# A change to a kernel

A Trainium2 kernel in Tile. Each change is traced through the code before it is run; then its result is given, and at the end why.

## The inputs

From the reference program:

~~~python
D_MODEL = 1024
BATCH = 1
SEQ = 128
DEPTH = 1
DEC_BATCH = 1
DEC_SEQ = 512
PAST_LEN = 128
GRID_W = 64
D_HYENA = 1024
N_HEADS = 16
HEAD_DIM = 64
D_ATTN = N_HEADS * HEAD_DIM
WIN_ROWS_MAX = 8
WIN_COLS = 16
FILTER_EMB = 33
FILTER_BANDS = (FILTER_EMB - 1) // 2
FILTER_HIDDEN = 64
DECAY_TARGET = 1e-2
FAST_DECAY_PCT = 0.3
SLOW_DECAY_PCT = 1.5
MIN_DECAY = math.log(DECAY_TARGET) / SLOW_DECAY_PCT
MAX_DECAY = math.log(DECAY_TARGET) / FAST_DECAY_PCT
DECAY_SHIFT = 0.05
LN_EPS = 1e-5
ALPHA = (2.0 * DEPTH) ** 0.25
BETA = (8.0 * DEPTH) ** -0.25
D_IN = 4 * D_HYENA + 4 * D_ATTN + 2 * D_MODEL
NEG_INF = -1e30
kernel_name = "hyena_natten_gated_deepnorm_step"
_drawn_inputs = setup_inputs
def setup_inputs(seed: int = 0) -> dict:
    key = jax.random.key(seed)
    ks = jax.random.split(key, 24)
    def nrm(k, shape, s):
        return jax.random.normal(k, shape, jnp.float32) * s
    return {
        "x_prompt": nrm(ks[0], (BATCH, SEQ, D_MODEL), 1.0),
        "x_sample": nrm(ks[1], (DEC_BATCH, DEC_SEQ, D_MODEL), 1.0),
        "c": nrm(ks[2], (DEC_BATCH, D_MODEL), 1.0),
        "cache_k": nrm(ks[3], (DEC_BATCH, DEPTH, PAST_LEN, N_HEADS, HEAD_DIM), 1.0),
        "cache_v": nrm(ks[4], (DEC_BATCH, DEPTH, PAST_LEN, N_HEADS, HEAD_DIM), 1.0),
        "c_ctx": nrm(ks[5], (D_MODEL,), 1.0),
        "w_ada": nrm(ks[6], (DEPTH, D_MODEL, 3 * D_MODEL), 0.5 * D_MODEL ** -0.5),
        "b_ada": nrm(ks[7], (DEPTH, 3 * D_MODEL), 0.02),
        "w_in": nrm(ks[8], (DEPTH, D_MODEL, D_IN), D_MODEL ** -0.5),
        "conv_w": nrm(ks[9], (DEPTH, 3, 3 * D_HYENA), 0.5),
        "conv_b": nrm(ks[10], (DEPTH, 3 * D_HYENA), 0.02),
        "filt_w1": nrm(ks[11], (DEPTH, FILTER_EMB, FILTER_HIDDEN), FILTER_EMB ** -0.5),
        "filt_b1": nrm(ks[12], (DEPTH, FILTER_HIDDEN), 0.1),
        "filt_w2": nrm(ks[13], (DEPTH, FILTER_HIDDEN, FILTER_HIDDEN), FILTER_HIDDEN ** -0.5),
        "filt_b2": nrm(ks[14], (DEPTH, FILTER_HIDDEN), 0.1),
        "filt_w3": nrm(ks[15], (DEPTH, FILTER_HIDDEN, 2 * D_HYENA), 0.1 * FILTER_HIDDEN ** -0.5),
        "filt_freq": 1.0 + nrm(ks[16], (DEPTH, 2, FILTER_HIDDEN), 0.1),
        "hyena_d": nrm(ks[17], (DEPTH, D_HYENA), 0.5),
        "rpb": nrm(ks[18], (DEPTH, N_HEADS, 2 * WIN_ROWS_MAX - 1, 2 * WIN_COLS - 1), 0.1),
        "w_bh": nrm(ks[19], (DEPTH, D_HYENA, D_MODEL), BETA * D_HYENA ** -0.5),
        "w_ba": nrm(ks[20], (DEPTH, D_ATTN, D_MODEL), BETA * D_ATTN ** -0.5),
        "w_out": nrm(ks[21], (DEPTH, D_MODEL, D_MODEL), BETA * D_MODEL ** -0.5),
        "ln_g": 1.0 + nrm(ks[22], (DEPTH, D_MODEL), 0.01),
        "ln_b": nrm(ks[23], (DEPTH, D_MODEL), 0.01),
    }
def setup_inputs(seed=0):
    import zlib
    import numpy as np
    out = dict(_drawn_inputs(seed))
    spreads = {}
    factors = {'c': 2.863,
     'cache_k': 8.0,
     'cache_v': 8.0,
     'conv_w': 3.017,
     'conv_b': 8.0,
     'filt_w1': 4.364,
     'filt_b1': 8.0,
     'filt_w2': 4.569,
     'filt_b2': 8.0,
     'filt_w3': 4.2,
     'filt_freq': 8.0,
     'hyena_d': 4.01,
     'rpb': 8.0,
     'w_bh': 3.058,
     'w_ba': 4.928,
     'w_out': 2.879,
     'ln_g': 5.65,
     'ln_b': 5.817}
    for name, (base, spread) in spreads.items():
        noise = np.random.default_rng([zlib.crc32(name.encode()), seed]).standard_normal(out[name].shape)
        drawn = base * np.exp(spread * noise) if base else spread * noise
        out[name] = __import__('jax').numpy.asarray(drawn.astype(out[name].dtype))
    for name, factor in factors.items():
        out[name] = (out[name] * factor).astype(out[name].dtype)
    return out
~~~

## The kernel

This version passes the check below. Parts that the changes do not touch are left out, as marked.

~~~python
# ... lines 1 to 3 stand in the diff
import concourse.bass as bass
import concourse.tile as tile
from concourse import mybir
from concourse._compat import with_exitstack
F32 = mybir.dt.float32
F32R = mybir.dt.float32r
AF = mybir.ActivationFunctionType
ALU = mybir.AluOpType
PSUM = bass.MemoryType.PSUM
D = 1024
LP = 128
LS = 512
NK = 8
NT = 640
HALF = 320
PC = 0
SC = 128
B7, B01 = slice(128, 192), slice(192, 320)
GAP = SC + 1
NG = LP + 1 + LS
# ... lines 24 to 26 left out
BIG = 1e30
T_Q, T_K, T_V, T_GA, T_MH, T_MA, T_BH, T_BA, T_WO = 32, 40, 48, 56, 64, 72, 80, 88, 96
PACKS = (
    (("cc", 16), ("bss", 16), ("sel", 2)),
    (("fs1", 2), ("fs2", 2), ("fw1", 64), ("fw2", 128)),
    (("convw", 96), ("hyd", 8), ("ident", 128)),
)
KP = slice(768, 896)
# ... lines 35 to 37 left out
def tile_hyena_natten_step(ctx: ExitStack, tc: tile.TileContext, a, o):
    nc = tc.nc
    P = 128
    def f(ap):
        return ap.bitcast(F32)
    def fr(ap):
        return ap.bitcast(F32R)
    def two(t):
        return t.rearrange("p (a b) -> p a b", a=2)
    pinned = [True]
    last = []
    def load_to(dst, src):
        ins = nc.sync.dma_start(dst, src)
        last[:] = [ins]
        if pinned[0]:
            tc.keep_in_program_order(ins)
    def weave(main, side, n_main, n_side):
        done, taken = 0, 0
        for _ in main:
            done += 1
            while taken * n_main < done * n_side:
                if next(side, StopIteration) is StopIteration:
                    break
                taken += 1
        for _ in side:
            pass
    def now(gen):
        while True:
            try:
                next(gen)
            except StopIteration as end:
                return end.value
    left, right = ctx.enter_context(ExitStack()), ctx.enter_context(ExitStack())
    const = left.enter_context(tc.tile_pool(name="const", bufs=1))
    wp = left.enter_context(tc.tile_pool(name="wp", bufs=2))
    yhp = left.enter_context(tc.tile_pool(name="yhp", bufs=1))
    hp = right.enter_context(tc.tile_pool(name="hp", bufs=1, side="right"))
    ps_mm = ctx.enter_context(tc.tile_pool(name="ps_mm", bufs=2, space=PSUM))
    ps_ax = ctx.enter_context(tc.tile_pool(name="ps_ax", bufs=4, space=PSUM))
    def aux(name):
        return ps_ax.tile([P, 512], F32, tag="aux", name=name)
    def split(dst_h, dst_l, src, eng=None):
        hi = nc.scalar.activation(dst_h, src, AF.Copy)
        return hi, (eng or nc.vector).tensor_tensor(dst_l, src, f(dst_h), op=ALU.subtract)
# ... lines 82 to 87 stand in the diff
        c0 = 0
        for name, n in PACKS[i]:
            out[name] = pack[:, c0 : c0 + n]
            c0 += n
    load_pack(0)
    cc, sel = out["cc"], out["sel"]
    bss = const.tile([P, 2, NK], F32, tag="bss", name="bss")
    hH = hp.tile([P, NK, NT], F32R, tag="hH", name="hH")
    hL = hp.tile([P, NK, NT], F32R, tag="hL", name="hL")
    st = const.tile([P, NK, 32], F32, tag="st", name="st")
    early, raws, banks = {}, {}, {}
    def wraw(i):
        raws[i] = wp.tile([P, 1024], F32, tag="raw", name=f"raw{i}")
        load_to(raws[i][:], a["wall"][i])
    def wtile(i, eng=None, dst=None, width=P):
        if i in early:
            return early.pop(i)
        if i not in raws:
            wraw(i)
        if dst is None:
            wh = wp.tile([P, 1024], F32R, tag="wh", name=f"wh{i}")
            wl = wp.tile([P, 1024], F32R, tag="wl", bufs=3, name=f"wl{i}")
            dst = [wh[:]], [wl[:]]
        raw, n = raws.pop(i), 1024 // len(dst[0])
        if eng == "dma":
            (wh,), (wl,) = dst
            nc.scalar.activation(wl, raw[:], AF.Copy, scale=-1.0)
            nc.gpsimd.dma_start(wl, a["wall"][i], accum_op=ALU.add)
            nc.scalar.activation(wh, raw[:], AF.Copy)
        else:
            for j, (wh, wl) in enumerate(zip(*dst)):
                split(wh, wl, raw[:, n * j : n * j + n], eng)
        return [[w[c // n][:, c % n : c % n + width] for c in range(0, 1024, width)] for w in dst]
    def mm3(out, lh, ll, rh, rl, start=True, stop=True):
        nc.tensor.matmul(out, lh, rh, start=start, stop=False, skip_group_check=True)
        nc.tensor.matmul(out, lh, rl, start=False, stop=False, skip_group_check=True)
        nc.tensor.matmul(out, ll, rh, start=False, stop=stop, skip_group_check=True)
    def bank(i, ps_pair=None):
        if ps_pair:
            return (*ps_pair, None)
        both = ps_mm.tile([P, 2, 512], F32, tag="mm", name=f"mm{i}")
        return both[:, 0], both[:, 1], both
    def accumulate(ps, w, k, xh, xl, lead=(0, 1, 2)):
# ... lines 131 to 138 left out
    def proj(i, xh=None, xl=None, eng=None):
        if i in banks:
            return banks.pop(i)
        w = wtile(i, eng)
        ps = bank(i)
        for k in range(NK):
            accumulate(ps, w, k, xh[k] if xh else hH[:, k], xl[k] if xl else hL[:, k])
            if k < NK - 1:
                yield
        return ps
# ... lines 149 to 154 left out
    def temp(tag, name, bufs=1):
# ... lines 156 to 163 left out
        ps = [aux(f"ps_f{n}{hf}") for hf in range(2)]
# ... lines 165 to 198 left out
    def prologue():
# ... lines 200 to 213 left out
        def begin(i, dst=None, ps_pair=None):
            early[i] = wtile(i, dst=dst)
            banks[i] = bank(i, ps_pair)
        def step(n):
            for _ in range(n):
                next(filt, None)
# ... lines 220 to 287 left out
    def dft_consts():
        raw = out["dft"]
# ... lines 290 to 293 left out
        for nd, src in ((ndH, dftH), (ndL, dftL)):
# ... lines 295 to 307 left out
    def filter_spectrum(q):
# ... lines 309 to 325 left out
        def src(cls):
# ... lines 327 to 382 left out
    for i in range(2):
# ... lines 384 to 387 left out
        zss.append(zs)
# ... lines 389 to 392 left out
    def gapped_product(y, x):
        nc.vector.tensor_tensor(y[:, :LP], y[:, :LP], x[:, :LP], op=ALU.mult)
        xs, yb = by_row(x[:, GAP:NG]), y[:, SC : SC + LS]
        for b0, n, src in ((0, 1, xs[:, :, 7:8]), (1, 7, xs[:, :, 0:7])):
            ys = from_blocks(yb[:, 64 * b0 : 64 * (b0 + n)], n)
            nc.vector.tensor_tensor(ys, ys, src, op=ALU.mult)
    def conv_tile(i, dst):
        lo, hi, _ = yield from proj(i, eng="dma")
# ... lines 401 to 403 left out
        nc.scalar.activation(zs[:, 1 : 1 + LP], lo[:, :LP], AF.Copy)
        nat = by_row(zs[:, GAP + 1 : NG + 1])
        nc.scalar.activation(nat[:, :, 7:8], from_blocks(lo[:, B7], 1), AF.Copy)
        nc.scalar.activation(nat[:, :, 0:2], from_blocks(lo[:, B01], 2), AF.Copy)
        nc.scalar.activation(nat[:, :, 2:7], from_blocks(hi[:, :HALF], 5), AF.Copy)
        d = dst[:, :NG]
        nc.scalar.activation(d, zs[:, 1 : 1 + NG], AF.Identity, scale=convw[:, i, 1:2], bias=convw[:, i, 3:4])
        for c in (0, 2):
            nc.vector.scalar_tensor_tensor(d, zs[:, c : c + NG], convw[:, i, c : c + 1], d, op0=ALU.mult, op1=ALU.add)
    def gate_tile(i, dst, eng=None):
        ps = (yield from proj(i, eng=eng))[2]
        nc.scalar.activation(two(dst), ps[:, :, :HALF], AF.Tanh, scale=0.5)
        nc.vector.scalar_tensor_tensor(two(dst), two(dst), 1.0, ps[:, :, :HALF], op0=ALU.add, op1=ALU.mult)
    def quarter_head(q):
        us = []
        out[f"u{q}"] = us
        for i in range(2):
            n = 2 * q + i
            u = hw.tile([P, NG + 1], F32, tag="u", bufs=4, name=f"u{n}")
            x1 = hwa.tile([P, NG + 1], F32, tag="cv", bufs=2, name=f"x1_{n}")
            yield from conv_tile(n, u)
            yield
            yield from conv_tile(8 + n, x1)
            nc.vector.tensor_tensor(u[:, :NG], u[:, :NG], x1[:, :NG], op=ALU.mult)
            us.append(u)
            yield
    half_done = set()
# ... lines 431 to 436 stand in the diff
        for i in range(2):
            n = 2 * q + i
            x0 = hwa.tile([P, NG + 1], F32, tag="cv", bufs=2, name=f"x0_{n}")
            yield from conv_tile(16 + n, x0)
            yield
            yh[n] = row(yhp, "yh", f"yh{n}")
            yield from gate_tile(24 + n, yh[n][:], "dma")
            gapped_product(yh[n], x0)
            gate_conv(n)
            yield
    def long_conv(q):
        us, F, ident = out[f"u{q}"], out[f"F{q}"], out["ident"]
        def src(cls):
            ps = aux(f"ut{q}_{cls}")
            for i in range(2):
                s = us[i][:, GAP + cls : NG : 4] if cls < 4 else us[i][:, :LP]
                nc.tensor.transpose(ps[:, i * P : i * P + P], s, ident)
            uh = hw.tile([P, 256], F32R, tag="uhl", bufs=4, name=f"uh{q}_{cls}")
            ul = hw.tile([P, 256], F32R, tag="uhl", bufs=4, name=f"ul{q}_{cls}")
            split(uh[:], ul[:], ps[:, :256])
# ... lines 457 to 461 left out
        for g in range(2):
            srcs = [src(2 * g), src(2 * g + 1)]
# ... lines 464 to 468 left out
            if g == 0:
                nc.scalar.activation(e[:, 0:2], two(pc[:]), AF.Copy)
                nc.scalar.activation(e[:, 2:4], two(psn[:]), AF.Copy)
            else:
                nc.vector.tensor_tensor(plus[:, 0:2], e[:, 0:2], two(pc[:]), op=ALU.add)
                nc.vector.tensor_tensor(minus[:, 0:4:3], e[:, 0:2], two(pc[:]), op=ALU.subtract)
                nc.vector.tensor_tensor(plus[:, 2:4], e[:, 2:4], two(psn[:]), op=ALU.add)
                nc.vector.tensor_tensor(minus[:, 1:3], e[:, 2:4], two(psn[:]), op=ALU.subtract)
            yield
        s4 = src(4)
        pp = aux(f"p_X{q}")
        dft_pair((pp[:, 0:256], pp[:, 256:512]), 4, *s4)
        nc.scalar.activation(X[:, 4:10:5], two(pp[:]), AF.Copy)
# ... lines 482 to 487 left out
        W = hw.tile([P, 10, 256], F32, tag="W", name=f"W{q}")
# ... lines 489 to 493 left out
        R = out[f"R{q}"] = X
# ... lines 495 to 498 left out
    def long_conv_back(q):
        us, ident, hyd, R, W = out[f"u{q}"], out["ident"], out[f"hyd{q}"], out[f"R{q}"], out[f"W{q}"]
# ... lines 501 to 518 left out
        for g, rs_ in enumerate(((0, 2), (1, 3), (4,))):
            pb = aux(f"yb{q}_{g}")
            dst = ye[:, 2 * g : 2 * g + 2] if g < 2 else yp[:]
# ... lines 522 to 531 left out
            nc.scalar.activation(dst, two(pb[:]) if g < 2 else pb[:, :256], AF.Copy)
            yield
        outp = aux(f"yp{q}")
        for i in range(2):
            nc.tensor.transpose(outp[:, i * P : i * P + P], yp[:, i * P : i * P + P], ident)
        for i in range(2):
            up = us[i][:, :LP]
            nc.vector.scalar_tensor_tensor(
                up, up, hyd[:, i : i + 1], outp[:, i * P : i * P + P], op0=ALU.mult, op1=ALU.add
            )
        for i in range(2):
            n = 2 * q + i
            oy = aux(f"y{n}")
            for j, r in enumerate((0, 2, 1, 3)):
                nc.tensor.transpose(oy[:, r * P : r * P + P], ye[:, j, i * P : i * P + P], ident)
            uv = us[i][:, GAP:NG].rearrange("p (m r) -> p r m", r=4)
            nc.vector.scalar_tensor_tensor(
                uv, uv, hyd[:, i : i + 1], oy[:].rearrange("p (r m) -> p r m", r=4), op0=ALU.mult, op1=ALU.add
# ... lines 550 to 553 left out
    def braid(x, y):
        gens = [x, y]
        while gens:
            for g in list(gens):
                if next(g, StopIteration) is StopIteration:
                    gens.remove(g)
                else:
                    yield
    def chain(*gens):
        for g in gens:
            yield from g
    with tc.manual_schedule(engines={mybir.EngineType.PE, mybir.EngineType.DVE, mybir.EngineType.Activation}):
        prologue()
    tc.keep_in_program_order(last[0])
    head = quarter_head(0)
    next(head)
    dft_consts()
    weave(head, filter_spectrum(0), 2 + NK, N_FILTER)
    pinned[0] = False
# ... lines 573 to 579 stand in the diff
        return slice(LP + 64 * b, LP + 64 * (b + n))
    PS_ = slice(PC, PC + LP)
    SLOT = dict(q=NT, ql=NT, k=896, kl=896, v=5 * 256)
    def slot(j, tag, name, dt=F32):
        pool = out["slots_l" if j % 2 == 0 else "slots_q" if tag[0] == "q" else "slots_r"]
        return pool.tile([P, SLOT[tag]], dt, tag=tag, name=name)
    def whole(t):
        return t
    def heads_of(t):
        return two(t)[:, :, :P]
    def queries(j):
        lo, hi, _ = yield from proj(T_Q + j)
        q, ql = out[f"q{j}"], out[f"ql{j}"] = [slot(j, t, f"{t}{j}", F32R) for t in ("q", "ql")]
        parts = (
            (slice(0, 256), two, heads_of(lo[:, :384])), (slice(576, NT), whole, lo[:, B7]), (slice(256, 576), whole, hi[:, :HALF]),
        )
        for cs, shape, src in parts:
            nc.scalar.activation(shape(q[:, cs]), src, AF.Copy, scale=-0.125)
        for cs, shape, src in parts:
            nc.vector.scalar_tensor_tensor(shape(ql[:, cs]), src, -0.125, f(shape(q[:, cs])), op0=ALU.mult, op1=ALU.subtract)
        yield
    def keys(j):
        raw = const.tile([P, 196], F32, tag="pack1", name=f"ck{j}")[:, :P]
        load_to(raw, a["ck"][j])
        lo, hi, _ = yield from proj(T_K + j)
        k, kl = out[f"k{j}"], out[f"kl{j}"] = [slot(j, t, f"{t}{j}", F32R) for t in ("k", "kl")]
        kp = const.tile([P, P], F32, tag="kp", name=f"kp{j}")
        parts = (
            (slice(704, 768), whole, lo[:, B7]), (slice(0, 128), whole, lo[:, B01]), (KP, whole, lo[:, PS_]),
            (slice(128, 192), whole, hi[:, :64]), (slice(320, 832), heads_of, two(hi[:, 64:HALF])),
        )
        for cs, shape, src in parts:
            nc.scalar.activation(shape(k[:, cs]), src, AF.Copy)
            if cs == KP:
                nc.scalar.activation(kp[:], src, AF.Copy)
        for cs, shape, src in parts:
            nc.vector.tensor_tensor(shape(kl[:, cs]), src, f(shape(k[:, cs])), op=ALU.subtract)
        nc.sync.dma_start(o["new_kT"][j], kp[:])
        nc.scalar.activation(heads_of(k[:, 192:704]), raw.unsqueeze(1).to_broadcast([P, 2, P]), AF.Copy)
        for cs in (slice(192, 320), slice(448, 576)):
            nc.vector.tensor_tensor(kl[:, cs], raw, f(k[:, cs]), op=ALU.subtract)
        yield
    def values(m):
        w = [wtile(T_V + 2 * m + i, width=256) for i in range(2)]
        ps = ps_mm.tile([P, 2, 512], F32, tag="mm", name=f"v{m}")
        v = slot(m, "v", f"v{m}")
        out[f"v{m}"] = v
        def passes(k):
            wh, wl = w[k // 4][0][k % 4], w[k // 4][1][k % 4]
            return ((hH, wh, k == 0, False), (hL, wh, False, False), (hH, wl, False, k == NK - 1))
        for half in range(2):
            ks = range(4 * half, 4 * half + 4)
            for k in ks:
                for x, wk, first, last in passes(k):
                    for t in range(4):
                        nc.tensor.matmul(
                            ps[:, t // 2, t % 2 * 256 : t % 2 * 256 + 256], x[:, k, P * t : P * t + P], wk,
                            start=first and t % 2 == 0, stop=last, skip_group_check=True,
                        )
                yield
            if half:
                nc.scalar.activation(v[:, :1024], ps[:].rearrange("p a b -> p (a b)"), AF.Copy)
            else:
                pe = ps_mm.tile([P, 2, 512], F32, tag="mm", name=f"ve{m}")[:, 0]
            for k in ks:
                for x, wk, first, last in passes(k):
                    nc.tensor.matmul(pe[:, :256], x[:, k, P * 4 :], wk, start=first, stop=last, skip_group_check=True)
            yield
        nc.scalar.activation(v[:, 1024:], pe[:, :256], AF.Copy)
        nc.sync.dma_start(o["new_v"][:, m * 256 : m * 256 + 256], v[:, :256])
        yield
    N_VALUES = 11
    def hand_over():
        yield from quarter_tail(3)
        hwa_stack.close()
        out["slots_l"] = left.enter_context(tc.tile_pool(name="slots_l", bufs=1))
        out["slots_q"] = left.enter_context(tc.tile_pool(name="slots_q", bufs=1))
        yield from chain(queries(0), keys(0), values(0), gate_a(0), queries(1))
        out["slots_r"] = left.enter_context(tc.tile_pool(name="slots_r", bufs=1))
# ... lines 659 to 670 stand in the diff
        for i in range(4):
            tm = at.tile([P, 1024], F32, tag=f"tm{i}", name=f"tm{i}")
            for c in (192, 448, 704):
                nc.gpsimd.memset(tm[:, c : c + P], 0.0)
            tms.append(tm)
        biases[0] = [bias_tile(h) for h in range(2)]
        for b, c in ((0, 0), (3, 320)):
            for h in range(2):
# ... lines 679 to 685 stand in the diff
        tm = tms[hd % 4]
        nc.gpsimd.tensor_tensor(tm[:, :192], mask[:, :192], tb[:, 64:], op=ALU.subtract)
        nc.gpsimd.tensor_tensor(two(tm[:, 320:832])[:, :, :P], two(mask[:, 192:448]), two(tb[:]), op=ALU.subtract)
        nc.gpsimd.tensor_tensor(tm[:, 832:], mask[:, 448:], tb[:, :192], op=ALU.subtract)
        return tm
    def score(dst, j, qs, ks):
        q, ql, k, kl = (out[f"{t}{j}"] for t in ("q", "ql", "k", "kl"))
        for i, (x, y) in enumerate(((q, k), (ql, k), (q, kl))):
            for h in range(2):
                nc.tensor.matmul(dst[h], x[rows(h), qs], y[rows(h), ks], start=i == 0, stop=i == 2, skip_group_check=True)
    def scores(j, b, s):
        lo, hi = KWIN[b]
        score([t[:, : hi - lo] for t in s], j, blk(2 * b, 2), slice(lo, hi))
    LIVE = (slice(64, 384), slice(0, 384), slice(0, 384), slice(0, 320))
    def probs(j, b, s, tm):
        lo, hi = TWIN[b]
        res = []
        for h in range(2):
            p = edges[b, h] if b in (0, 3) else at.tile([P, 384], F32, tag="p", bufs=5, name=f"p{j}_{h}_{b}")
            pv = p[:, LIVE[b]]
            sm = at.tile([P, 3], F32, tag="sm", bufs=8, name=f"sm{j}_{h}_{b}")
            nc.vector.tensor_tensor_reduce(
                pv, s[h][:, : hi - lo], tm[h][:, lo:hi], 1.0, 3.0e38, ALU.add, ALU.min, accum_out=sm[:, 0:1]
            )
            nc.scalar.activation(pv, pv, AF.Exp, scale=-1.0, bias=sm[:, 0:1], accum_out=sm[:, 1:2])
            nc.vector.reciprocal(sm[:, 2:3], sm[:, 1:2])
            nc.gpsimd.tensor_scalar_mul(pv, pv, sm[:, 2:3])
            res.append(p)
# ... lines 714 to 720 left out
    def transposed(j, b, ps):
        res = []
        for h in range(2):
            pt = aux(f"pt{j}_{h}_{b}")
            for i, (_, c) in enumerate(CHUNKS[b]):
                nc.tensor.transpose(pt[:, i * P : i * P + P], ps[h][:, c : c + P], ident)
            ptS = at.tile([P, 384], F32, tag="pts", bufs=5, name=f"pts{j}_{h}_{b}")
            nc.scalar.activation(ptS[:], pt[:, :384], AF.Copy)
            res.append(ptS)
        return res
    def pvm(dst, lhs, rhs, start, stop):
        nc.tensor.matmul(dst, lhs, rhs, start=start, stop=stop, skip_group_check=True)
    head = {}
    def block_scores(n, s):
        j, b = divmod(n, 4)
        if b == 0:
            cv = at.tile([P, P], F32, tag="cacheV", bufs=2, name=f"cv{j}")
            load_to(cv[:], a["cv"][:, j * P : j * P + P])
            head[j] = dict(cv=cv, tm=biases.pop(j))
            score([t[:, 384:512] for t in s], j, slice(0, LP), KP)
        scores(j, b, s)
    def block_probs(n, s):
        j, b = divmod(n, 4)
        st_ = head[j]
        if b == 0:
            pp = st_["pp"] = at.tile([P, 2, P], F32, tag="p", bufs=5, name=f"pp{j}")
            sm = at.tile([P, 3, 2], F32, tag="smp", bufs=2, name=f"smp{j}")
            for h in range(2):
                nc.vector.tensor_reduce(sm[:, 0, h : h + 1], s[h][:, 384:512], axis=mybir.AxisListType.X, op=ALU.min)
                nc.scalar.activation(
                    pp[:, h], s[h][:, 384:512], AF.Exp, scale=-1.0, bias=sm[:, 0, h : h + 1], accum_out=sm[:, 1, h : h + 1]
                )
        st_[b] = probs(j, b, s, st_["tm"])
        if b == 0:
            nc.vector.reciprocal(sm[:, 2], sm[:, 1])
            for h in range(2):
                nc.gpsimd.tensor_scalar_mul(pp[:, h], pp[:, h], sm[:, 2, h : h + 1])
        if b == 1 and j + 1 < NK:
            biases[j + 1] = [bias_tile(2 * j + 2 + h) for h in range(2)]
# ... lines 760 to 782 stand in the diff
        spare = [t[:, 384:] for n, pair in ss.items() if n % 4 or not ns for t in pair]
        for n in ns:
            block_scores(n, ss[n])
        for n in (2 * i - 4, 2 * i - 3):
            if n >= 0:
                block_values(n, spare.pop(0))
        j, b = divmod(2 * i - 4, 4)
        if b == 2 and j >= 0:
            if not spare:
                spare.append(aux(f"op{j}")[:, 384:])
            prompt_values(j, spare.pop(0))
            del head[j]
        for n in ns:
            block_probs(n, ss[n])
    def turned(i):
        for n in (2 * i - 2, 2 * i - 1):
            j, b = divmod(n, 4)
            st_ = head[j]
            if b == 0:
                pt = aux(f"ptp{j}")
                for h in range(2):
                    nc.tensor.transpose(pt[:, h * P : h * P + P], st_["pp"][:, h], ident)
                ptp = st_["ptp"] = at.tile([P, 2 * P], F32, tag="pts", bufs=5, name=f"ptsp{j}")
                nc.scalar.activation(ptp[:], pt[:, : 2 * P], AF.Copy)
            st_["t", b] = transposed(j, b, st_[b])
    def attend(j):
        for i in range(2 * j, 2 * j + 2 if j < 7 else 2 * j + 4):
            tiled(i)
            yield
            if 0 < i < 17:
                turned(i)
                yield
    N_ATT = 4
    def gate_a(j):
# ... lines 817 to 854 stand in the diff
            for i in range(4):
                raw = wp.tile([P, D], F32, tag="raw", name=f"gate{pair}{i}")
# ... lines 857 to 878 stand in the diff
    eps = lp.tile([P, 1], F32, tag="eps", name="eps")
    nc.gpsimd.memset(eps[:], LN_EPS)
    def gate_bias():
        selr = lp.tile([P, 2], F32R, tag="selr", name="selr")
        nc.scalar.activation(selr[:], sel, AF.Copy, scale=0.25)
        b0 = wp.tile([P, D], F32, tag="raw", name="b0")
        load_to(b0[:], a["rows"][0:1].to_broadcast([P, D]))
        gt = out["slots_r"].tile([P, 2, 384], F32R, tag="k", name="gt")
        for c0, n in ((0, 384), (384, 384), (768, 256)):
            cs = slice(c0, c0 + n)
            gh, gl = gt[:, 0, :n], gt[:, 1, :n]
            split(gh, gl, gpart[:, cs])
            for c in range(2):
                pg = aux(f"gb{c}{c0}")
                nc.tensor.matmul(pg[:, :n], selr[:, c : c + 1].to_broadcast([P, P]), gh, start=True, stop=False)
# ... lines 894 to 926 stand in the diff
    def out_tile(t, split_cols):
        c0 = PC if t == 0 else SC + (t - 1) * P
        if split_cols:
            po = [aux(f"out{t}_{i}") for i in range(len(split_cols))]
            parts = [[(po[i][:, : n], c, n)] for i, (c, n) in enumerate(split_cols)]
        else:
            ps = ps_mm.tile([P, 2, 512], F32, tag="mm", name=f"out{t}")
            parts = [[(ps[:, hf], hf * 512, 512) for hf in range(2)]]
        for part in parts:
            for k in range(NK):
                wh, wl = wo[k]
                for m, w, first, last in ((mH, wh, True, False), (mH, wl, False, False), (mL, wh, False, True)):
                    for dst, c, n in part:
                        ins = nc.tensor.matmul(
                            dst, m[k][:, c0 : c0 + P], w[:, c : c + n],
                            start=(first and k == 0), stop=(last and k == NK - 1), skip_group_check=True,
# ... lines 943 to 945 left out
        return [x for part in parts for x in part]
    def norm_tile(t, ps, last):
        x = fin.tile([P, D], F32, tag="x", bufs=2, name=f"x{t}")
        load_to(x[:], a["xB"][t])
        r = fin.tile([P, D], F32, tag="r", bufs=2, name=f"r{t}")
        st6 = fin.tile([P, 3, 6], F32, tag="st6", bufs=2, name=f"st6_{t}")
        g = gbc[:, 0 if t == 0 else 1]
        for i, (src, c, n) in enumerate(ps):
            h = slice(c, c + n)
            nc.vector.tensor_tensor(r[:, h], g[:, h], src, op=ALU.mult)
            nc.vector.scalar_tensor_tensor(r[:, h], x[:, h], ALPHA, r[:, h], op0=ALU.mult, op1=ALU.add)
# ... lines 957 to 963 left out
        if last:
            h = slice(960, 1024)
            ins = nc.vector.tensor_tensor(mv[:, 4:5], mv[:, 2:3], mv[:, 3:4], op=ALU.mult)
            tc.keep_in_program_order(ins)
            nc.scalar.activation(r[:, h], r[:, h], AF.Identity, scale=mv[:, 2:3], bias=mv[:, 4:5])
            nc.gpsimd.tensor_tensor(r[:, h], r[:, h], bc[:, 0, h], op=ALU.mult)
            nc.gpsimd.tensor_tensor(r[:, h], r[:, h], bc[:, 1, h], op=ALU.add)
# ... lines 971 to 981 left out
        ps = out_tile(t, ((0, 512), (512, 256), (768, 256)) if t == 4 else ())
        norm_tile(t, ps, t == 4)
def _host_constants():
# ... lines 985 to 1016 left out
    mask = np.full((128, 640), BIG)
# ... lines 1018 to 1026 left out
def _linspace(start, stop, n):
    f32 = np.float32
    step = np.arange(n - 1, dtype=f32) / f32(n - 1)
# ... lines 1030 to 1068 left out
def _packed(arrays):
    for i, parts in enumerate(PACKS):
        pack, c0 = np.zeros((128, sum(n for _, n in parts)), np.float32), 0
# ... lines 1072 to 1094 left out
~~~

## The check

Each version is built for the chip and then run in the instruction-level simulator with its race detector on. The run must end, and the outputs must be finite and agree with the reference within bounds. A version can fail by a data race, a semaphore race, a deadlock, NaN or inf, wrong values, a read of memory that it has not written, or a refusal by the build. The simulator fills memory that was never written with NaN and refuses most reads of bytes that still belong to an earlier tile. Tile gives a tile its slot at its first write; tiles of one tag take their slots in the order in which the code first writes them, while other ready work may be reordered; a deadlock over slots is found when the kernel is built. The race detector takes semaphore waits and drains, with what follows from them, as order. Queue order serves between TensorE's matmuls and transposes, except in the row-tile case below; on another engine it does not order a compute instruction's write after an earlier compute instruction's read, whatever the distance. It also counts as data races, when nothing orders them, two engines on one PSUM bank and 32-partition quadrant, reads included; two matmuls from different row tiles of one tiling mode into one bank and quadrant; and two Pool instructions in which different Q7 cores both read or both write the same 16 partitions, the cores being counted from each operand's start partition. A wait on an engine's compute instruction covers its earlier compute instructions. Most reads of SBUF or PSUM bytes last written under another tensor's name are refused, padding included.

## Change 1, to the kernel above

~~~diff
--- before.py
+++ after.py
@@ -1,3 +1,4 @@
+import itertools
 import math
 from contextlib import ExitStack
 import numpy as np
@@ -82,6 +83,8 @@
     def row(pool, tag, name, dt=F32, bufs=NK + 1):
         return pool.tile([P, NT], dt, tag=tag, bufs=bufs, name=name)
     out = {"yh": {}}
+    dram = ctx.enter_context(tc.tile_pool(name="dram", bufs=1, space=bass.MemoryType.DRAM))
+    yh_d, ya_d, mh_d, ma_d = (dram.tile([NK, P, NT], F32, tag=t, name=t) for t in ("yh_d", "ya_d", "mh_d", "ma_d"))
     def load_pack(i):
         pack = const.tile([P, sum(n for _, n in PACKS[i])], F32, tag=f"pack{i}", name=f"pack{i}")
         load_to(pack[:], a[f"pack{i}"])
@@ -431,6 +434,7 @@
     def gate_conv(n):
         if n in half_done:
             gapped_product(out["yh"][n], out[f"u{n // 2}"][n % 2])
+            nc.sync.dma_start(yh_d[n], out["yh"][n][:])
         half_done.add(n)
     def quarter_tail(q):
         yh = out["yh"]
@@ -573,7 +577,7 @@
     for q in range(3):
         weave(chain(quarter_head(q + 1), quarter_tail(q)), chain(long_conv(q), braid(long_conv_back(q), filter_spectrum(q + 1))),
               8 * NK, N_CONV + N_BACK + N_FILTER)
-    yh, ident = out["yh"], out["ident"]
+    ident = out["ident"]
     def rows(h):
         return slice(64 * h, 64 * h + 64)
     def blk(b, n):
@@ -659,12 +663,12 @@
         yield from chain(keys(1), values(1))
     tail = ctx.enter_context(ExitStack())
     ac = ctx.enter_context(ExitStack())
-    ya, tms, edges, biases = [], [], {}, {}
+    tms, edges, biases = [], {}, {}
     def attention_setup():
-        nonlocal at, mask
+        nonlocal at, mask, sp, tp
         hy.close()
-        yap = out["yap"] = tail.enter_context(tc.tile_pool(name="yap", bufs=1, side="right"))
-        ya.extend(row(yap, "ya", f"ya{j}", bufs=NK) for j in range(NK))
+        sp = ac.enter_context(tc.tile_pool(name="sp", bufs=1, side="right"))
+        tp = left.enter_context(tc.tile_pool(name="tp", bufs=1))
         at = ac.enter_context(tc.tile_pool(name="at", bufs=1, side="right"))
         mask = at.tile([P, 640], F32, tag="mask", name="mask")
         load_to(mask[:], a["mask"])
@@ -679,7 +683,7 @@
                 edges[b, h] = at.tile([P, 384], F32, tag=f"edge{b}{h}", name=f"edge{b}{h}")
                 nc.gpsimd.memset(edges[b, h][:, c : c + 64], 0.0)
         yield
-    at = mask = None
+    at = mask = sp = tp = None
     def bias_tile(hd):
         tb = at.tile([P, 256], F32, tag="tb", bufs=2, name=f"tb{hd}")
         load_to(tb[:], a["rpbT"][hd])
@@ -760,23 +764,25 @@
     def val(j, t, h):
         c = 256 * t + P * (j % 2) + 64 * h
         return out[f"v{j // 2}"][:, c : c + 64]
-    def gated(j, cols, o_):
-        nc.vector.tensor_tensor(ya[j][:, cols], out[f"sg{j}"][:, cols], o_, op=ALU.mult)
+    def gated(j, o_, *spans):
+        yo = tp.tile([P, P], F32, tag="yo", bufs=3, name=f"yo{j}")
+        c0 = 0
+        for cols in spans:
+            n = cols.stop - cols.start
+            nc.vector.tensor_tensor(yo[:, c0 : c0 + n], out[f"sg{j}"][:, cols], o_[:, c0 : c0 + n], op=ALU.mult)
+            nc.sync.dma_start(ya_d[j][:, cols], yo[:, c0 : c0 + n])
+            c0 += n
     def block_values(n, o_):
         j, b = divmod(n, 4)
         for i, (t, _) in enumerate(CHUNKS[b]):
             for h in range(2):
                 lhs = head[j]["cv"][:, rows(h)] if t is None else val(j, t, h)
                 pvm(o_[rows(h)], lhs, head[j]["t", b][h][:, i * P : i * P + P], i == 0, i == 2)
-        if b < 3:
-            gated(j, slice(192 + P * b, 320 + P * b), o_)
-        else:
-            gated(j, slice(576, NT), o_[:, :64])
-            gated(j, B7, o_[:, 64:])
+        gated(j, o_, *((slice(192 + P * b, 320 + P * b),) if b < 3 else (slice(576, NT), B7)))
     def prompt_values(j, o_):
         for h in range(2):
             pvm(o_[rows(h)], val(j, 0, h), head[j]["ptp"][:, h * P : h * P + P], True, True)
-        gated(j, slice(PC, PC + LP), o_)
+        gated(j, o_, PS_)
     def tiled(i):
         ns = [n for n in (2 * i, 2 * i + 1) if n < 4 * NK]
         ss = {n: [aux(f"s{n}_{h}") for h in range(2)] for n in ns} or {0: [aux(f"ov{i}_{h}") for h in range(2)]}
@@ -817,38 +823,156 @@
         out[f"sg{j}"] = sg = at.tile([P, NT], F32, tag="sg", bufs=2, name=f"sg{j}") if j else row(yhp, "yh", "sg0")
         yield from gate_tile(T_GA + j, sg[:])
         yield
-    def mix_h():
-        homes = ((0, "q"), (0, "k"), (0, "v"), (), (0, "ql"), (0, "kl"), (1, "q"), (1, "ql"))
-        for n in range(NK):
-            th = slot(*homes[n], f"mh{n}") if homes[n] else th
-            th, pair = (pair[:, NT:], None) if n == 3 else (th[:, :NT], th)
-            ps = (yield from proj(T_MH + n))[2]
-            nc.scalar.activation(two(th), ps[:, :, :HALF], AF.Tanh, scale=0.5)
-            out[f"mh{n}"] = th
-            yield
+    CS = (slice(0, HALF), slice(HALF, NT))
+    SUMS = ("t1", "t3", "t2", "t4")
+    tok = {t: [[], []] for t in SUMS}
+    def token_sums(r):
+        def part(t, i, j):
+            return f(t[:, 4 * i + 2 * r : 4 * i + 2 * r + 2, CS[j]])
+        def step(dst, i, j, sign):
+            for t in (hH, hL):
+                nc.vector.tensor_tensor(dst, dst, part(t, i, j), op=ALU.add if sign > 0 else ALU.subtract)
+        t1, t2 = (two(row(sp, "s", f"ts{r}{i}", bufs=2)[:]) for i in range(2))
+        def keep(name, t):
+            pools = [(yhp, "yh", NK + 1)] * 8 if r == 0 else [(tp, "tr", 4)] * 4 + [(sp, "tr", 3)] * 3 + [(yhp, "yh", NK + 1)]
+            for i in range(2):
+                pool, tag, bufs = pools[2 * SUMS.index(name) + i]
+                tok[name][i].append(row(pool, tag, f"{name}_{r}{i}", F32R, bufs))
+            split(two(tok[name][0][r][:]), two(tok[name][1][r][:]), t)
+        nc.vector.tensor_tensor(t1, part(hH, 0, 1), part(hL, 0, 1), op=ALU.add)
+        yield
+        nc.vector.tensor_tensor(t2, t1, part(hH, 0, 0), op=ALU.subtract)
+        nc.vector.tensor_tensor(t2, t2, part(hL, 0, 0), op=ALU.subtract)
+        yield
+        keep("t1", t2)
+        yield
+        nc.vector.tensor_tensor(t1, part(hH, 1, 1), t1, op=ALU.subtract)
+        nc.vector.tensor_tensor(t1, t1, part(hL, 1, 1), op=ALU.add)
+        yield
+        keep("t3", t1)
+        yield
+        step(t2, 1, 1, -1)
+        yield
+        keep("t2", t2)
+        yield
+        step(t2, 1, 0, 1)
+        yield
+        keep("t4", t2)
+    def operand(name):
+        if name in tok:
+            return lambda i, k: tok[name][i][k // 2][:, HALF * (k % 2) : HALF * (k % 2) + HALF]
+        i0, j = int(name[1]) - 1, int(name[2]) - 1
+        return lambda i, k: (hH, hL)[i][:, 4 * i0 + k, CS[j]]
+    ORDER = ("b11", "t2", "t3", "t1", "b21", "t4", "b22")
+    RING = ("wh", "wl", "wl", "wh", "wl")
+    def pair_tile(i0, i1, use):
+        for i in (i0, i1):
+            if i not in raws:
+                wraw(i)
+        ra, rb = raws.pop(i0), raws.pop(i1)
+        a11, a12, a21, a22 = (r[:, 512 * h : 512 * h + 512] for r in (ra, rb) for h in range(2))
+        src = {0: a11, 4: a12, 5: a22}
+        wb = {}
+        def wsum(j, x, y, op, dst=None):
+            src[j] = dst if dst is not None else row(sp, "s", f"s{j}_{i0}", bufs=2)[:, :512]
+            nc.vector.tensor_tensor(src[j], x, y, op=op)
+        def prep(j):
+            if j > 6:
+                return
+            wb[j] = wp.tile([P, 2, 512], F32R, tag=RING[j % 5], bufs=2 if RING[j % 5] == "wh" else 3, name=f"wb{i0}_{j}")
+            split(wb[j][:, 0], wb[j][:, 1], src[j])
+        def halfrow(tag, bufs, name):
+            return sp.tile([P, HALF], F32, tag=tag, bufs=bufs, name=f"{name}{i0}")[:]
+        wsum(2, a11, a21, ALU.subtract)
+        wsum(1, src[2], a22, ALU.subtract)
+        for j in range(3):
+            prep(j)
+        wsum(3, a21, a22, ALU.add)
+        wsum(6, a12, src[1], ALU.add, src[1])
+        for j in range(3, 5):
+            prep(j)
+        acc = {}
+        for j in range(7):
+            if j in (0, 2):
+                both = ps_mm.tile([P, 2, 512], F32, tag="mm", name=f"sp{i0}_{j}")
+                acc["xyvz"[j]], acc["xyvz"[j + 1]] = both[:, 0, :HALF], both[:, 1, :HALF]
+            dst, x = acc["xyvzxvz"[j]], operand(ORDER[j])
+            for k in range(4):
+                wh, wl = (wb[j][:, i, P * k : P * k + P] for i in range(2))
+                for i, (wk, xi) in enumerate(((wh, 0), (wh, 1), (wl, 0))):
+                    nc.tensor.matmul(
+                        dst, wk, x(xi, k), start=j < 4 and k == 0 and i == 0, stop=k == 3 and i == 2, skip_group_check=True,
+                    )
+                if k == 1:
+                    yield
+            if j == 0:
+                u = halfrow("u", 1, "u")
+                nc.scalar.activation(u, dst, AF.Copy)
+            elif j == 1:
+                nc.vector.tensor_tensor(u, dst, u, op=ALU.add)
+            elif j == 4:
+                use(0, 0, dst)
+            else:
+                if j != 3:
+                    c = halfrow("c", 4, f"c{j}_")
+                nc.vector.tensor_tensor(c, dst, c if j == 3 else u, op=ALU.add)
+                if j != 2:
+                    use(*{3: (1, 1), 5: (1, 0), 6: (0, 1)}[j], c)
+            prep(j + 5)
+            yield
+    def mix(m):
+        t0, dst = (T_MH, mh_d) if m < 4 else (T_MA, ma_d)
+        n0 = 2 * (m % 4)
+        def use(i, hf, src):
+            th = sp.tile([P, HALF], F32, tag="c", bufs=4, name=f"th{m}")[:] if hf == i == 0 else src
+            nc.scalar.activation(th, src, AF.Tanh, scale=0.5)
+            nc.sync.dma_start(dst[n0 + i][:, CS[hf]], th)
+        return pair_tile(t0 + n0, t0 + n0 + 1, use)
+    N_PAIR = 14
+    def alongside(main, side, every):
+        for i, _ in enumerate(main):
+            if i % every == every - 1:
+                next(side, None)
+            yield
+        for _ in side:
+            pass
     weave(hand_over(), chain(long_conv(3), long_conv_back(3), attention_setup()), 6 * NK + N_VALUES, N_CONV + N_BACK + 1)
+    token = [token_sums(0), token_sums(1)]
     def mains(j):
         if j < 3:
-            return (gate_a(j + 1), queries(j + 2), keys(j + 2)), 3 * NK
+            plain = chain(gate_a(j + 1), queries(j + 2), keys(j + 2))
+            if j < 2:
+                return (alongside(plain, itertools.islice(token[j], 8), 3),), 3 * NK
+            return (plain, token[0], token[1], mix(0)), 3 * NK + N_PAIR
         return {
-            3: ((values(2), queries(5)), NK + N_VALUES),
-            4: ((gate_a(4), keys(5), queries(6)), 3 * NK),
-            5: ((gate_a(5), keys(6), values(3)), 2 * NK + N_VALUES),
-            6: ((gate_a(6), queries(7), keys(7), gate_a(7)), 4 * NK),
-            7: ((mix_h(),), 7 * NK),
+            3: ((values(2), queries(5), mix(1)), NK + N_VALUES + N_PAIR),
+            4: ((gate_a(4), keys(5), queries(6), mix(2)), 3 * NK + N_PAIR),
+            5: ((gate_a(5), keys(6), values(3), mix(3)), 2 * NK + N_VALUES + N_PAIR),
+            6: ((gate_a(6), queries(7), keys(7), gate_a(7), mix(4)), 4 * NK + N_PAIR),
+            7: ((mix(5), mix(6), mix(7)), 3 * N_PAIR),
         }[j]
     with tc.manual_schedule(engines={mybir.EngineType.PE}):
         for j in range(8):
             main, n_main = mains(j)
             weave(chain(*main), attend(j), n_main, N_ATT if j < 7 else N_ATT + 3)
     ac.close()
+    def yh_home(i):
+        if i < 4:
+            return slot(0, ("q", "ql", "k", "kl")[i], f"yhs{i}", F32R)[:, :NT]
+        return row(yhp, "yh", f"yhs{i}", F32R)[:] if i < 13 else row(tp, "tr", f"yhs{i}", F32R, 4)[:]
+    yhH, yhL = [], []
+    stage = slot(0, "v", "yhraw")
+    for n in range(NK):
+        raw = stage[:, NT * (n % 2) : NT * (n % 2) + NT]
+        load_to(raw, yh_d[n])
+        yhH.append(yh_home(2 * n))
+        yhL.append(yh_home(2 * n + 1))
+        split(yhH[n], yhL[n], raw)
     mp = tail.enter_context(tc.tile_pool(name="mp", bufs=1, side="right"))
     lp = left.enter_context(tc.tile_pool(name="lp", bufs=1))
     gpart = slot(1, "v", "gpart")[:, :D]
-    yhH = [row(lp, "yhH", f"yhH{n}", F32R, NK) for n in range(NK)]
-    yhL = []
-    yaH = [row(mp, "yaH", f"yaH{n}", F32R, NK) for n in range(NK)]
-    yaL = []
+    yaHs, yaLs = (hp.tile([P, NK, NT], F32R, tag=t, name=f"ya_{t}") for t in ("hH", "hL"))
+    yaH, yaL = ([t[:, n] for n in range(NK)] for t in (yaHs, yaLs))
     def gate_rows():
         for pair in range(2):
             ps = aux(f"gate{pair}")
@@ -857,22 +981,20 @@
                 ada(16 + 4 * pair + i, ps[:, i * P : i * P + P], raw[:])
                 yield
             nc.scalar.activation(gpart[:, pair * 512 : pair * 512 + 512], ps[:], AF.Copy)
-    def mix_a(n):
-        ps = now(proj(T_MA + n))[2]
-        th = mp.tile([P, NT], F32, tag="th", bufs=3, name=f"mta{n}")
-        nc.scalar.activation(two(th[:]), ps[:, :, :HALF], AF.Tanh, scale=0.5)
+    def mixed(src, n, tag, bufs):
+        th = row(mp, tag, f"{tag}{n}", bufs=bufs)
+        load_to(th[:], src[n])
         return th
     side = gate_rows()
-    mtas = [mix_a(0), mix_a(1)]
+    mhs = []
     for n in range(NK):
-        yhL.append(row(yhp, "yh", f"yhL{n}", F32R))
-        split(yhH[n][:], yhL[n][:], yh[n][:])
-    for n in range(NK):
-        th = out[f"mh{n}"]
+        th = mixed(mh_d, n, "mh", NK)
+        mhs.append(th)
         ps = now(proj(T_BH + n, yhH, yhL))[2]
-        nc.vector.scalar_tensor_tensor(two(th), two(th), 1.0, ps[:, :, :HALF], op0=ALU.add, op1=ALU.mult)
-        yaL.append(row(out["yap"], "ya", f"yaL{n}", F32R, NK)[:] if n else slot(1, "kl", "yaL0", F32R)[:, :NT])
-        split(yaH[n][:], yaL[n], ya[n][:])
+        nc.vector.scalar_tensor_tensor(two(th[:]), two(th[:]), 1.0, ps[:, :, :HALF], op0=ALU.add, op1=ALU.mult)
+        raw = slot(1, ("q", "ql")[n % 2], f"yaraw{n}")
+        load_to(raw[:], ya_d[n])
+        split(yaH[n], yaL[n], raw[:])
         next(side, None)
     mH, mL = yhH, yhL
     gbc = lp.tile([P, 2, D], F32, tag="gbc", name="gbc")
@@ -894,33 +1016,33 @@
                 nc.tensor.matmul(pg[:, :n], selr[:, c : c + 1].to_broadcast([P, P]), gl, start=False, stop=True)
                 nc.vector.scalar_tensor_tensor(gbc[:, c, cs], b0[:, cs], 0.25, pg[:, :n], op0=ALU.mult, op1=ALU.add)
     for n in range(NK):
-        th = mtas.pop(0)
-        if n + 2 < NK:
-            mtas.append(mix_a(n + 2))
+        th = mixed(ma_d, n, "ma", 3)
         ps = now(proj(T_BA + n, yaH, yaL))[2]
         nc.vector.scalar_tensor_tensor(two(th[:]), two(th[:]), 1.0, ps[:, :, :HALF], op0=ALU.add, op1=ALU.mult)
-        nc.vector.tensor_tensor(th[:], th[:], out[f"mh{n}"], op=ALU.add)
-        split(mH[n][:], mL[n][:], th[:])
+        nc.vector.tensor_tensor(th[:], th[:], mhs[n][:], op=ALU.add)
+        split(mH[n], mL[n], th[:])
         next(side, None)
         if n == 4:
             gate_bias()
-    wo = []
-    woh = lp.tile([P, D], F32R, tag="woh", name="woh")
-    wol = wp.tile([P, D], F32R, tag="wl", bufs=3, name="wol0")
-    wohH = hp.tile([P, 5, D], F32R, tag="hH", name="wohH")
-    wolH = hp.tile([P, 5, D], F32R, tag="hL", name="wolH")
-    for k in range(NK):
+    wo = {}
+    for k in (0, 1, 2, 3, 4, 6, 7, 5):
         raw = wp.tile([P, D], F32, tag="raw", name=f"wo{k}")
         load_to(raw[:], a["wall"][T_WO + k])
-        if k == 0:
-            wo.append((woh[:], wol[:]))
-        elif k < 6:
-            wo.append((wohH[:, k - 1], wolH[:, k - 1]))
+        if k < 4:
+            wh, wl = (lp.tile([P, D], F32R, tag=f"{t}{k}", name=f"{t}{k}")[:] for t in ("woh", "wol"))
         else:
-            wh = wp.tile([P, D], F32R, tag="wh", name=f"woh{k}")
-            wl = wp.tile([P, D], F32R, tag="wl", bufs=3, name=f"wol{k}")
-            wo.append((wh[:], wl[:]))
-        split(*wo[k], raw[:])
+            if k == 4:
+                wh = slot(0, "v", "woh4", F32R)[:, :D]
+            elif k == 5:
+                wh = slot(1, "v", "woh5", F32R)[:, :D]
+            else:
+                wh = wp.tile([P, D], F32R, tag="wh", name=f"woh{k}")[:]
+            if k == 5:
+                wl = wp.tile([P, D], F32R, tag="raw", name="wol5")[:]
+            else:
+                wl = wp.tile([P, D], F32R, tag="wl", bufs=3, name=f"wol{k}")[:]
+        wo[k] = wh, wl
+        split(wh, wl, raw[:])
     tail.close()
     fin = ctx.enter_context(tc.tile_pool(name="fin", bufs=1, side="right"))
     bc = fin.tile([P, 2, D], F32, tag="bc", name="bc")
~~~

### Trace

1. The diff, in order.
 - Imports `itertools`; adds a DRAM pool with `yh_d, ya_d, mh_d, ma_d`, each [8,128,640].
 - `gate_conv` stores `yh[n]` to `yh_d[n]`.
 - `attention_setup` opens `sp` (right, in `ac`) and `tp` (left) instead of `yap`.
 - `gated` writes a `yo` tile (tag "yo", 3 slots) and stores its spans to `ya_d`.
 - `mix_h` goes; `token_sums`, `operand`, `pair_tile`, `mix`, `alongside` come in, with tags "s", "tr", "u", "c", "wh", "wl", "raw", "yh" and two "mm" tiles per pair.
 - `mains` is rescheduled.
 - The tail reloads yh, ya, mh and ma from DRAM, puts `yaHs`/`yaLs` in hp's "hH"/"hL" slots, and gives `wo` new homes.

2. Is the seven-product algebra right? With A the weights (out tile × k half) and B the tokens (k half × column half): `src[2]`=A11−A21=S3, `src[1]`=S3−A22=−S2, `src[3]`=A21+A22=S1, `src[6]`=A12−S2=S4. In `token_sums`, t1=B12−B11 and t3=B22−B12. `step(t2, 1, 1, -1)` gives T1−B22=−T2, and `step(t2, 1, 0, 1)` gives B21−T2=−T4. The product of −S2 and −T2 is P6.
 - j=0: x=P1, `u`=P1. j=1: `u`=P1+P6. j=2: c=u+P7.
 - j=3: c+=P5, stored as (1,1), which is C22.
 - j=4: x+=A12·B21, stored as (0,0), C11.
 - j=5: v=P7−A22·T4; plus u, stored as (1,0), C21.
 - j=6: z=P5+P3; plus u, stored as (0,1), C12.
 All four agree with Winograd's form. `operand` takes `tok[name][i][k // 2]`, half k%2, so k=3 is r=1 and second half: chunk 4i+3, as `part` cut it.

3. PSUM flags: `start=j < 4 and k == 0 and i == 0` opens x, y, v, z once, each alone in its bank. Products 4, 5 and 6 continue with start false. The Trainium skill's PSUM page says `last_mm` has no effect on the bits, so the adds land on P1, P7 and P5. Between them ACT or DVE reads x, v, z; Tile serialises accesses by two engines to one bank. `use(0, 0, dst)` reads PSUM by ACT, which is legal; each DVE sum has a single PSUM input.

4. Weight ring. Preps 0..4 take wh, wl, wl, wh, wl: all 2+3 slots. `prep(5)` wants wh after product 0 has read `wb[0]` (wh). `prep(6)` wants wl after product 1 has read `wb[1]` (wl). Raw tiles hold both "raw" slots until `prep(4)` reads a12, and one of them until `prep(5)` reads a22. Tag "s": `src[2]` and `src[1]` fill two slots, and `wsum(3)` comes after `prep(2)`, the last read of `src[2]`; `wsum(6)` overwrites `src[1]` after `prep(1)`. "c": four tiles per mix, four slots, each freed by its store. This closes.

5. Does `token_sums` deadlock on "s"? It has eight yields, then `keep("t4")`. `islice(token[j], 8)` stops before that last keep, which runs in j=2. So ts00 is free after `keep("t3")` and ts10 takes it in j=1, but ts01 is held until r=0's `keep("t4")`, which the code issues in j=2, after ts11's first write. Hence ts11 waits on later code. A cycle would need `keep("t4")` of r=0 to wait on ts11. It needs only ts01 and two "yh" slots. Only PE is in manual order at this point, and no PE instruction reads the tokens before `mix(0)`, which is issued after both keeps. DVE and ACT work that is ready may be moved ahead, so ts01 is released and ts11 proceeds. No cycle, but it leans on reordering.

6. "yh" ring, nine slots: yh0..7 (freed by the new store), sg0, then eight r=0 token tiles, then t4_11. sg0 plus eight is nine. The tenth, t4_11, comes in j=2, and sg0's last reader is `prompt_values(0)` at i=3 inside `attend(1)`, so it is free. "tr" in `tp` gets four r=1 tiles, "tr" in `sp` three, "yh" one: eight, as `pools` lists. `tok` appends keep r=0 before r=1 for every name, t4 included, as `token[0]` precedes `token[1]` in j=2.

7. DRAM coverage. ya_d: blocks 0..2 write 192..576, block 3 writes 576..640 and 128..192, the prompt 0..128: all 640. mh_d and ma_d: four (i, hf) pieces for each of four mixes, n0=0,2,4,6. yh_d: whole rows on the second `gate_conv(n)`, after `half_done` holds n. These are DRAM tiles, so Tile tracks store against load. The skill's DMA page warns that one queue does not order a reader after a writer; the semaphore Tile places for the dependency does.

8. Tail homes. yh halves: indices 0..3 in slots_l q, ql, k, kl; 4..12 nine "yh" slots; 13..15 three of tp's four "tr". All token tiles are dead after `mix(7)`. `stage` halves are 0..640 and 640..1280 of v's 1280 columns. `yaHs` waits for hH's last reader, also before this point. `gate_rows` has eight yields; the ninth `next`, at BA n=0, writes the second half of `gpart`, before `gate_bias` at n=4.

9. `wo`: k=0..3 in lp; 4 in slots_l v after `stage`; 5 in slots_r v after `gpart`; 6, 7 in wh. wl holds 4, 6, 7: three slots. `wol5` sits in "raw" beside raw 5 because k=5 is last: two slots. `wo` is a dict keyed by k, as `out_tile` indexes it.

10. Space, bytes per partition, against about 208 KiB (about 212,800). Visible const about 3488, wp 28672, yhp 23040, slots_l 17408, slots_q 5120, slots_r 12288, hp 40960: 130976.
 - Attention: sp 5120+7680+1280+5120=19200; tp 10240+1536=11776; at 2560+16384+6144+2048+7680+7680+1024+5120 and about 320 small =48960. Sum 210912, about 1,900 left.
 - Tail: 130976+11776, mp 20480+7680, lp 32768+8192+64: 211936, about 900 left.
 - After `tail.close()`, `fin` has 24 KiB for bc, x and r plus small tiles, against mp's 28160.
 Left-out const tiles could tip this; none printed does.

11. Repeated name `yo{j}` for several tiles: whether names must be unique is not printed. Operands: DVE inputs start at partition 0, and the gate product has one PSUM input, so port and quadrant rules hold. `tp` and `sp` are `nonlocal` and set before any caller after the weave.

12. No fault was found. Riskiest are ts11's slot, closed by `keep("t4")` of r=0 needing nothing behind it, and the margin of about 900 bytes. The reloads from DRAM close by step 7's coverage. The forecast is that the version passes, with a slot or space refusal as the remaining doubt.

Verdict before the run: it passes the check (chance of passing: 75 in 100).

### Result

The version deadlocked.

~~~text
DeadlockException: Deadlock detected!
Tile cv3_5786 (needed by I-5787, InstDMACopy from kernel.py::51) is waiting for a slot of tag 'cacheV' of pool 'at' (bufs=2); all of that tag's slots are held by cv1_4816, cv2_5234.
Tile ck5_6434 (needed by I-6435, InstDMACopy from kernel.py::51) is waiting for a slot of tag 'pack1' of pool 'const' (bufs=1); all of that tag's slots are held by ck4_5444.
Tile k4_5564 (needed by I-5579, InstActivation from kernel.py::622) is waiting for a slot of tag 'k' of pool 'slots_l' (bufs=1); all of that tag's slots are held by k2_4778.
Tile tb10_6380 (needed by I-6381, InstDMACopy from kernel.py::51) is waiting for a slot of tag 'tb' of pool 'at' (bufs=2); all of that tag's slots are held by tb8_5855, tb9_5860.
Tile sg3_5216 (needed by I-5355, InstActivation from kernel.py::418) is waiting for a slot of tag 'sg' of pool 'at' (bufs=2); all of that tag's slots are held by sg1_4447, sg2_4798.
Tile raw52_5756 (needed by I-5757, InstDMACopy from kernel.py::51) is waiting for a slot of tag 'raw' of pool 'wp' (bufs=2); all of that tag's slots are held by raw64_5590, raw65_5592.
Tile mm44_5452 (needed by I-5453, InstMatmult from kernel.py::138) is waiting for a slot of tag 'mm' of pool 'ps_mm' (bufs=2); all of that tag's slots are held by mm36_5363, mm59_5223.
Tile q4_5436 (needed by I-5438, InstActivation from kernel.py::601) is waiting for a slot of tag 'q' of pool 'slots_l' (bufs=1); all of that tag's slots are held by q2_4707.
Tile wb64_4_5613 (needed by I-5614, InstActivation from kernel.py::81) is waiting for a slot of tag 'wl' of pool 'wp' (bufs=3); all of that tag's slots are held by wb64_1_5601, wb64_2_5604, wl44_5449.
Tile wb64_3_5610 (needed by I-5611, InstActivation from kernel.py::81) is waiting for a slot of tag 'wh' of pool 'wp' (bufs=2); all of that tag's slots are held by wb64_0_5598, wh44_5448.
If the tiles on a line above must be live at the same time, raise bufs= for their tag or give some of them another tag.
[cut]
~~~

## Trying a fix

The message, which is cut, has q4 waiting on q2, k4 on k2, sg3 on sg1 and sg2, and mm44 on mm36 and mm59. `gate_a(3)` and `queries(4)` hold both "mm" slots until sg1 and q2 are free; `tiled(5)` holds the last readers of both. PE keeps code order. With `n_main` 24, `weave` issued attention's steps at main steps 1, 7, 13 and 19, so `tiled(5)` preceded `keys(4)`, which starts at 17. `3 * NK + N_PAIR` makes 38 and steps 1, 10, 20, 29: mm44's matmuls stand before the `tiled(5)` they need. A repair must issue `tiled(5)` by step 16. Weighing j=2 by its plain part does so and keeps `mix(0)`. The larger counts for j=3 to 6 place `tiled(7)`, `tiled(9)`, `tiled(11)` and `tiled(13)` early enough.

~~~diff
--- before.py
+++ after.py
@@ -944,5 +944,5 @@
             if j < 2:
                 return (alongside(plain, itertools.islice(token[j], 8), 3),), 3 * NK
-            return (plain, token[0], token[1], mix(0)), 3 * NK + N_PAIR
+            return (plain, token[0], token[1], mix(0)), 3 * NK
         return {
             3: ((values(2), queries(5), mix(1)), NK + N_VALUES + N_PAIR),
~~~

`tiled(5)` returns to main step 13, before mm44, so sg3 and q4 get their slots and both "mm" tiles are freed; `mix(0)` runs after all four attention steps and needs none of them. The patch adds no space. Doubt remains over what the deadlock hid: ts11 waits for a later `keep("t4")`, and the reloads in the tail have not been run. Chance of passing: 69 in 100.

The patched version passed the check.

The pass confirms that `tiled(5)` stood too late, and that the counts for j=3 to 6 close; the patched version was not run on a chip. It cures the fault, giving up attention steps beside `mix(0)`. "must issue `tiled(5)` by step 16" holds only while `plain` leads. "needs none of them" is false: `mix(0)`'s "mm" slots need k4 written, hence `tiled(5)`. With `n_main` 38 kept, a side count of 6 in `weave` for j=2 would also put `tiled(5)` at main step 13; that version was not run.

## Why change 1 failed

`with tc.manual_schedule(engines={mybir.EngineType.PE})` fixes PE in code order, so a matmul that needs a slot must not precede the PE work whose end frees that slot. `weave` sets that order: it takes a side step when `taken * n_main < done * n_side`. The old count `3 * NK` protected these lines, because it matched the three plain generators and kept `tiled(5)` ahead of `keys(4)`.

On a chip. The build stops while the instructions are being ordered, so no program exists and nothing reaches a chip.

The trace in hindsight. No step recounted the weave for j=2. Step 1 says only "`mains` is rescheduled", and step 5 stops at "Only PE is in manual order at this point", looking for a cycle on tag "s" alone. That left unchecked whether a longer `n_main` leaves attention where it was. Listing the main steps at which `attend(2)` advances, under the old count and the new one, would have shown the shift.

Step 12 named `ts11`'s slot and the margin of about 900 bytes as the riskiest. The patched version keeps both as they were and passes, so the reordering that step 5 leans on holds. Step 10's "Visible const about 3488" holds: the printed widths add up to 3448, and to 3488 once each tile is padded to 32 bytes per partition. The algebra, DRAM coverage and tail homes of steps 2, 7 and 8 hold on recount.

To carry over. When work is appended to a generator woven in proportion under a fixed PE order, recompute at which main step each side step now falls. Then check that the evacuation of every PSUM tile waits for no PE work issued after the matmul that needs that PSUM slot.
